# A change to a kernel

A Trainium2 kernel in raw Bass. Each change is traced through the code before it is run; then its result is given, and at the end why.

## The inputs

From the reference program:

~~~python
D_MODEL = 1024
BATCH = 1
SEQ = 256
DEPTH = 2
N_EVEN = (DEPTH + 1) // 2
N_ODD = DEPTH // 2
NORM_EPS = 1e-6
SSD_HEAD_DIM = 64
SSD_HEADS = 16
SSD_GROUPS = 2
SSD_HEADS_PER_GROUP = SSD_HEADS // SSD_GROUPS
SSD_STATE = 128
SSD_CHUNK = 128
CONV_WIDTH = 4
D_SSM = SSD_HEADS * SSD_HEAD_DIM
CONV_DIM = D_SSM + 2 * SSD_GROUPS * SSD_STATE
GLA_HEADS = 4
GLA_KEY_DIM = D_MODEL // 2
GLA_VAL_DIM = D_MODEL
GLA_HEAD_K = GLA_KEY_DIM // GLA_HEADS
GLA_HEAD_V = GLA_VAL_DIM // GLA_HEADS
GLA_GATE_RANK = 16
GLA_GATE_NORM = 16.0
GLA_CHUNK = 64
IN_SIZES = (D_SSM, CONV_DIM, SSD_HEADS, GLA_KEY_DIM, GLA_KEY_DIM, GLA_VAL_DIM, GLA_VAL_DIM, GLA_GATE_RANK)
IN_COLS = sum(IN_SIZES)
MIX_WIDTH = D_SSM + GLA_VAL_DIM
MLA_HEADS = 16
MLA_NOPE = 64
MLA_ROPE = 32
MLA_V = 64
MLA_Q_RANK = 384
MLA_KV_RANK = 256
ROPE_THETA = 10000.0
ATTN_BLOCK = 128
FFN_HIDDEN = -(-(8 * D_MODEL) // (3 * 256)) * 256
N_RET_HEADS = 4
RET_HEAD_DIM = 128
RET_WIDTH = N_RET_HEADS * RET_HEAD_DIM
def setup_inputs(seed=0):
    out = dict(first_inputs(seed))
    for name, value in second_inputs(seed + 1).items():
        if name != "x":
            out[name + "_2"] = value
    return out
def setup_inputs(seed=0):
    import zlib
    import numpy as np
    out = dict(_drawn_inputs(seed))
    spreads = {}
    factors = {'ssd_norm': 3.811,
     'gla_gk_b': 2.731,
     'gla_norm': 6.016,
     'mix_norm_odd': 8.0,
     'q_lora_norm': 8.0,
     'kv_lora_norm': 8.0,
     'q_nope_norm': 8.0,
     'q_rope_norm': 8.0,
     'k_nope_norm': 8.0,
     'k_rope_norm': 8.0,
     'ffn_norm': 2.72,
     'ret_norm_g_2': 31.237,
     'pool_scale_2': 22.693,
     'conv_b_pw1_2': 31.591,
     'conv_b_dw_2': 46.308,
     'conv_ln_g_2': 108.736,
     'conv_ln_b_2': 200.0,
     'conv_b_pw2_2': 200.0,
     'mixer_norm_g_2': 2.877,
     'ffn_norm_g_2': 8.0}
    for name, (base, spread) in spreads.items():
        noise = np.random.default_rng([zlib.crc32(name.encode()), seed]).standard_normal(out[name].shape)
        drawn = base * np.exp(spread * noise) if base else spread * noise
        out[name] = jnp.asarray(drawn.astype(out[name].dtype))
    for name, factor in factors.items():
        out[name] = (out[name] * factor).astype(out[name].dtype)
    return out
~~~

## The kernel

This version passes the check below. Parts that the changes do not touch are left out, as marked.

~~~python
from contextlib import ExitStack
import numpy as np
import concourse.bass as bass
from concourse import mybir
F32 = mybir.dt.float32
F32R = mybir.dt.float32r
I32 = mybir.dt.int32
U32 = mybir.dt.uint32
ALU = mybir.AluOpType
ACT = mybir.ActivationFunctionType
AX = mybir.AxisListType.X
P = 128
EPS = 1e-6
NR = 3
NH = 3
CH = 2048
# ... lines 17 to 26 left out
NCOL = _at
C0 = {"ident": (0, 128), "U": (128, 128), "gmask": (256, 128), "reset": (384, 256), "ones": (640, 128),
# ... lines 29 to 34 left out
def weight_plan():
    plan = [("w_in_s", 0, 8, 0, 32)]
    def stationary(w, c0, n):
        return [(w, 0, 8, c0 + 256 * j, 256) for j in range(n // 256)]
    def moving(w, c0, n):
        return [(w, 4 * k, 4, c0 + 512 * j, 512) for j in range(n // 512) for k in range(2)]
    def rows(w, n):
# ... lines 42 to 54 left out
    plan += rows("w_out", 8)[4:] + rows("w_out", 8)[:4] + ffn("0")
# ... lines 56 to 58 left out
    plan += rows("w_o", 4) + ffn("1")
    plan += moving("ret_w_in", 0, 2560) + rows("mix_w_out", 4)[2:] + rows("mix_w_out", 4)[:2] + ffn("2")
    plan += stationary("pw1", 0, 2048)
    plan += rows("pw2", 4) + ffn("3")
# ... lines 63 to 72 left out
STAGES = ("ssd", "ffn0", "mla", "ffn1", "ret", "ffn2", "conf", "ffn3", "end")
EARLY = {CHUNK["w_uq", 0]: CHUNK["up0", 3], CHUNK["w_uq", 1]: CHUNK["up0", 5], CHUNK["w_uq", 2]: CHUNK["up0", 7],
         CHUNK["w_ukv", 0]: CHUNK["up0", 9]}
RING = [n for n in range(len(PLAN)) if n not in EARLY]
PLACE = {n: i for i, n in enumerate(RING)}
ORDER = []
for _n in RING:
    ORDER += [_n] + [m for m, behind in EARLY.items() if behind == _n]
LOAD = {n: i for i, n in enumerate(ORDER)}
DIAG_LOADS = tuple(f"diag{i}" for i in range(5))
LOADS = DIAG_LOADS + ("x0", "x1", "ident", "c0", "cols", "w2", "c1", "c2", "pw", "pos", "rows", "fg")
class Tally:
    def __init__(self, sems):
        self.sems = sems
        self.value = {}
        self.again()
    def again(self):
        self.count = {}
        self.latest = {}
    def sig(self, key, *names, by=1):
        n = self.count.get(key, 0) + by
        self.count[key] = n
        for name in names:
            self.value[name] = (self.sems[key], n)
        self.latest[key.split(".")[0]] = (self.sems[key], n)
        return self.sems[key], by
    def at(self, name):
        return self.value.get(name, (None, 0))
# ... lines 101 to 129 left out
        self.arena, self.at = arena, 0
# ... lines 131 to 135 left out
def cut(ap, a, b=None):
    if b is None:
        return ap.rearrange("p (a b) -> p a b", a=a)
    return ap.rearrange("p (a b c) -> p a b c", a=a, b=b)
def bc(ap, shape, axis):
    return ap.unsqueeze(axis).to_broadcast(shape)
def f32(ap):
    return ap.bitcast(F32)
class SsdTiles:
    def __init__(self, arena):
        room = Room(arena)
        self.xbc = room(12 * 259, 12)
        self.xs = room(2048, 2)
        self.bt = room(256, 2)
        self.zs, self.gs, self.v = room(2048, 2), room(2048, 2), room(2048, 2)
        self.q, self.k, self.X, self.U = (room(1024) for _ in range(4))
        self.kend = room(1024, 2)
        self.S = room(1536, 2, 3)
# ... lines 154 to 159 stand in the diff
        small = room(32 * 14)
        self.w2 = room(512)
        a = 12 * 259 + 2304 + 2048
        self.acc = cut(arena[:, a:a + 3072], 12)
        self.xdt = cut(arena[:, 0:2048], 2)
        (self.dtr, self.nabs, self.u, self.w1, self.lw, self.dm, self.e0, self.dt, self.a, self.ea, self.acol,
         self.eac, self.dec) = [small[:, 32 * i:32 * i + 32] for i in range(13)]
class FfnTiles:
    def __init__(self, arena):
# ... lines 169 to 171 left out
        self.dg, self.rb = arena[:, 3072:3328], arena[:, 3328:3584]
        self.rb2 = bc(self.rb, [P, 2, 256], 1)
class MlaTiles:
    def __init__(self, arena):
        room = Room(arena)
        self.c1 = room(NC1)
# ... lines 178 to 190 left out
        self.maskadd = self.c1[:, 0:256]
        self.cos, self.sin = cut(self.c1[:, 256:288], 2), cut(self.c1[:, 288:320], 2)
        self.cosq, self.sinq = room(64, 2), room(64, 2)
        self.swap = self.o[:, 0, :].rearrange("p (t h e) -> p t h e", t=2, h=16)
class RetTiles:
    def __init__(self, arena):
        room = Room(arena)
        self.c2 = room(NC2)
# ... lines 199 to 204 left out
        self.pw = room(512)
# ... lines 206 to 212 left out
    def cst(self, name):
        a, n = C2[name]
        return self.c2[:, a:a + n]
# ... lines 216 to 222 left out
class ConfTiles:
    def __init__(self, arena):
        room = Room(arena)
        self.rows = room(1024)
# ... lines 227 to 234 left out
        self.dg = cut(self.prod[:, 0, :], 2)
        self.diag = room(2048 * len(DIAG_LOADS), 16 * len(DIAG_LOADS))
# ... lines 237 to 242 left out
def build(nc, d_x, d_ws, d_cols, d_c0, d_c1, d_c2, d_gkw2, d_poolw, d_rows, d_pos, d_diag, d_out):
    ctx = ExitStack()
    with ctx:
        def sb(name, shape, dt=F32):
            return ctx.enter_context(nc.sbuf_tensor(name, shape, dt))
        raw = sb("raw", [P, NR, CH])
        whi = sb("whi", [P, NH, CH], F32R)
        wlo = sb("wlo", [P, NH, CH], F32R)
        both = sb("both", [P, SLOTS, 512], F32R)
        ahi, alo = both[:, :, 0:256], both[:, :, 256:512]
        xt = sb("xt", [P, 2, 1024])
        cols = sb("cols", [P, NCOL])
        c0 = sb("c0", [P, NC0])
        st = sb("st", [P, 256])
# ... lines 257 to 266 left out
        keys += ["act.hi", "dve.lo"] + [f"sp.raw{i}" for i in range(NR)] + [f"sp.{n}" for n in LOADS] + ["sp.out"]
        tally = Tally({k: ctx.enter_context(nc.semaphore("s_" + k.replace(".", "_"))) for k in keys})
        sig, at, last = tally.sig, tally.at, tally.last
        spots = {}
        ssd, ffn, mla, ret, conf = (T(arena) for T in (SsdTiles, FfnTiles, MlaTiles, RetTiles, ConfTiles))
        final_g = arena[:, 6144:7168]
        final_x = cut(arena[:, 4096:6144], 2)
        ones = c0[:, C0["ones"][0]:C0["ones"][0] + 128]
        ident = c0[:, 0:128]
        UM = c0[:, C0["U"][0]:C0["U"][0] + 128]
        gmask = c0[:, C0["gmask"][0]:C0["gmask"][0] + 128].bitcast(U32)
        reset = c0[:, C0["reset"][0]:C0["reset"][0] + 256]
        mhalf = st[:, 128:129]
        eps = c0[:, C0["eps"][0]:C0["eps"][0] + 1]
        sc = 96.0 ** -0.5
        mx, sums = st[:, 32:64], st[:, 64:96]
        def col(name, i=0, n=1, parts=P):
            a = COLS[name][0] + i
            return cols[0:parts, a:a + n]
# ... lines 286 to 293 left out
        def raw_part(n):
            return raw[:, LOAD[n] % NR, 0:width(n)]
        def split_parts(n):
            if n in EARLY:
                return early[n]
            i = PLACE[n] % NH
            return whi[:, i, 0:width(n)], wlo[:, i, 0:width(n)]
        def sp_load(e, name, dst, src):
            e.dma_start(dst, src).then_inc(*sig(f"sp.{name}", f"in.{name}", by=16))
        def sp_program(e):
# ... lines 304 to 313 stand in the diff
                if n == CHUNK["w_o", 0]:
                    e.wait_ge(*at("x2.11"))
                    sp_load(e, "c1", mla.c1[:, :], d_c1)
                if n == CHUNK["ret_w_in", 0] + 4:
                    e.wait_ge(*at("x4.11"))
                    sp_load(e, "c2", ret.c2[:, :], d_c2)
                    sp_load(e, "pw", ret.pw, d_poolw)
                    sp_load(e, "pos", ret.pi, d_pos)
                for i in range(len(DIAG_LOADS)):
                    if n == CHUNK["gate2", 3 + i]:
                        if i == 0:
                            e.wait_ge(*at("x5.11"))
                        sp_load(e, DIAG_LOADS[i], conf.diag[:, 16 * i:16 * i + 16, :], d_diag[i].rearrange("p (a b) -> p a b", a=16))
                if n == CHUNK["pw1", 0] + 4:
                    e.wait_ge(*at("x6.11"))
                    sp_load(e, "rows", conf.rows, d_rows[:, 0:1024])
                if n == CHUNK["gate3", 6] + 4:
                    e.wait_ge(*at("x7.11"))
                    sp_load(e, "fg", final_g, d_rows[:, 1024:2048])
                e.wait_ge(*at(f"lo{ORDER[p - NR]}"))
                if n == 4:
                    e.wait_ge(*at("lo1.b"))
                e.dma_start(raw[:, p % NR, 0:width(n)], d_ws[n, :, 0:width(n)]).then_inc(
                    *sig(f"sp.raw{p % NR}", f"raw{n}", by=16))
            for t in range(2):
                e.wait_ge(*at(f"end.{t}"))
                e.dma_start(d_out[0, t * P:(t + 1) * P, :], final_x[:, t, :]).then_inc(
                    *sig("sp.out", f"out.{t}", by=16))
            e.wait_ge(*at("out.1"))
        def pe_program(e):
            ring = Ring(spots)
            def claim(name, b=None, keep=False):
                b, gone = ring.take(name, b, keep)
                if gone:
                    e.wait_ge(*at(gone))
                return banks[b]
# ... lines 350 to 357 left out
            def tr(out, a):
                k = a.shape[0]
                return e.transpose(out, a, ident[0:k, 0:k])
            def stationary(key, n, b, done, first=None, mid=None):
                wh, wl = weights(n)
                for i in range(2):
                    if mid and i == 1:
                        mid()
                    for k in range(8):
                        if n == 1 and i == 0 and k == 4:
                            e.wait_ge(*at("lo1.b"))
# ... lines 369 to 386 left out
            def moving(key, n, bs, ncols, k0, done=None, first=None, mid=None, at_k=2):
                wh, wl = weights(n)
                kk = PLAN[n][2]
                for k in range(kk):
# ... lines 391 to 394 left out
                    for t in range(2):
                        m = mm3(bs[t][:, 0:ncols], ahi[:, k0 + k, 128 * t:128 * t + 128],
# ... lines 397 to 401 left out
            def rows_out(key, s, n, bs, slots, ready, first, final, mid=None):
                wh, wl = weights(n)
                for i, (t, c) in enumerate(((0, 0), (1, 0), (0, 1), (1, 1)) if mid else ((0, 0), (0, 1), (1, 0), (1, 1))):
                    if mid and i == 3:
                        mid()
                    for k, slot in enumerate(slots):
                        if i == 0:
                            e.wait_ge(*at(ready[k]))
                        m = mm3(bs[2 * t + c][:, :], ahi[:, slot, 128 * t:128 * t + 128],
# ... lines 411 to 415 left out
            def turn_half(key, s, c):
                for t in range(2):
                    e.wait_ge(*at(xname(s, t, c)))
                for j in range(4 * c, 4 * c + 4):
                    if j % 2 == 0:
                        b = claim(f"xT{s}.{j // 2}", (j // 2) if s % 2 or not c else j // 2 + 2)
                    for t in range(2):
                        o = 256 * (j % 2) + 128 * t
                        m = tr(b[:, o:o + 128], xt[:, t, 128 * j:128 * j + 128])
                    if j % 2:
                        m.then_inc(*sig(key, f"xT{s}.{j // 2}"))
            def opened(key, n, names, done, s):
                wh, wl = weights(n)
                for k0 in (0, 4):
                    for i in range(2):
# ... lines 431 to 433 left out
                        for k in range(k0, k0 + 4):
                            fs = slice(128 * i, 128 * i + 128)
                            if i == 0:
                                e.wait_ge(*at(f"xlo{s}.{k}"))
                            e.matmul(b[:, :], wh[:, k, fs], both[:, k, :], start=k == 0, stop=k == 7,
                                     skip_group_check=True)
                            m = e.matmul(b[:, 256:512], wl[:, k, fs], ahi[:, k, :], start=False, stop=k == 7,
# ... lines 441 to 456 stand in the diff
                    if ready:
                        e.wait_ge(*at(ready))
                    m2 = min(2, count - j)
                    for i in range(m2):
                        for t in range(2):
                            m = tr(b[:, 256 * i + 128 * t:256 * i + 128 * t + 128], srcs(t, j + i))
                    m.then_inc(*sig(key, f"{name}.{j // 2}"))
            def ssd_stage():
                key, T = "pe.ssd", ssd
# ... lines 466 to 473 stand in the diff
                    for k in range(8):
                        m = mm3(b[0:32, 0:256], wh[:, k, :], wl[:, k, :], ahi[:, k, :], alo[:, k, :], k == 0, k == 7)
                    m.then_inc(*sig(key, "small", "done0"))
                def turn_xs(t, c):
                    b = claim(f"xs{t}{c}")
                    e.wait_ge(*at("conv2"))
                    for i in range(4):
                        m = tr(b[:, 128 * i:128 * i + 128], T.xbc[:, 4 * c + i, 3 + 128 * t:131 + 128 * t])
# ... lines 482 to 496 left out
                def outputs(n):
# ... lines 498 to 502 left out
                    for i in range(4):
                        h = 8 * g + 4 * hh + i
                        m = e.matmul(yb[:, 64 * (4 * hh + i):64 * (4 * hh + i) + 64],
                                     T.M[:, n % 3, 128 * i:128 * i + 128], T.xdt[:, c, 64 * h:64 * h + 64],
# ... lines 507 to 522 left out
                def kend_turn():
                    for t in range(2):
                        b = claim(f"ke{t}")
                        e.wait_ge(*at("ke"))
                        for h in range(4):
                            m = tr(b[:, 128 * h:128 * h + 128], T.U[:, 256 * h + 128 * t:256 * h + 128 * t + 128])
# ... lines 529 to 537 left out
                def states(h):
# ... lines 539 to 543 left out
                    for c in (0, 2, 1):
                        rows = slice(64 * (c % 2), 64 * (c % 2) + 64)
                        m = e.matmul(bb[c % 2][:, 256 * (c // 2):256 * (c // 2) + 256],
                                     T.kend[rows, c // 2, 128 * h:128 * h + 128], T.v[rows, c // 2, vs], start=True,
                                     stop=True)
                    m.then_inc(*sig(key, f"st{h}"))
                def head(h, spot=None):
# ... lines 551 to 554 left out
                    for t in range(2):
                        e.matmul(b[:, 256 * t:256 * t + 256], T.sT[:, 512 * t + 128 * h:512 * t + 128 * h + 128],
                                 T.v[:, t, vs], start=True, stop=True, skip_group_check=True)
                        for c in (2 * t, 2 * t + 1):
                            if c:
                                r0 = 64 * (c % 2)
                                m = e.matmul(b[r0:r0 + 64, 256 * t:256 * t + 256],
# ... lines 562 to 564 left out
                for j in range(6):
                    stationary(key, 1 + j, claim(f"cv{j}"), f"cv{j}", None if j else 0, None if j else small)
                    if j == 0:
                        b = claim("glT")
                        e.wait_ge(*at("gl"))
                        for t in range(2):
                            m = tr(b[:, 32 * t:32 * t + 32], T.glT[0:32, 128 * t:128 * t + 128])
                        m.then_inc(*sig(key, "glT"))
                    if j == 2:
                        gb = [claim("gk0"), claim("gk1")]
                        e.wait_ge(*at("in.w2"))
                        for h in range(4):
                            m = e.matmul(gb[h // 2][:, 256 * (h % 2):256 * (h % 2) + 256],
                                         T.w2[0:16, 128 * h:128 * h + 128], T.glT[0:16, :], start=True, stop=True)
                        m.then_inc(*sig(key, "gk"))
                    if j == 4:
                        b = claim("acol")
                        e.wait_ge(*at("a"))
                        e.wait_ge(*at("in.c0"))
# ... lines 584 to 596 left out
                for c in range(2):
                    bs = [claim(f"v{c}.{t}") for t in range(2)]
# ... lines 599 to 602 left out
                def turn(j):
                    kt = 2 * j if j < 4 else 2 * (j - 4)
                    src = T.gs if j < 4 else T.zs
                    turn_slots(key, f"ot{j}", lambda t, i: src[:, t, 128 * (kt + i):128 * (kt + i) + 128], 2,
                               f"yg{j}" if j < 4 else ("ys" if j == 4 else None), j if j < 2 else None)
                for c in range(4):
                    bs = [claim(f"gz{c}.{t}") for t in range(2)]
# ... lines 610 to 638 left out
                bs = open_out(0)
# ... lines 640 to 646 left out
            def ffn_stage(f):
                s, key = 2 * f + 1, f"pe.ffn{f}"
                def rstd_rows():
                    b = claim(f"f{f}.rb", 4)
                    e.wait_ge(*at(f"f{f}.dg"))
                    e.matmul(b[:, 0:256], ones, ffn.dg, start=True, stop=True).then_inc(*sig(key, f"f{f}.rbm"))
                following = (lambda: turn_half(("pe.mla", "pe.ret")[f], s + 1, 0)) if f < 2 else None
                for j in range(12):
# ... lines 655 to 661 left out
                    if j == 1:
                        bs = open_out(s)
# ... lines 664 to 668 left out
            def mla_stage():
# ... lines 670 to 672 left out
                bs = [claim(f"dq0.{t}", 2 + t) for t in range(2)]
                moving(key, n0, bs, 512, 0, None, 2, lambda: turn_half(key, 2, 1))
                moving(key, n0 + 1, bs, 512, 4, "dqm0", 2)
                bs = [claim(f"dq1.{t}") for t in range(2)]
# ... lines 677 to 756 left out
                bs = open_out(2)
# ... lines 758 to 765 left out
            def ret_stage():
# ... lines 767 to 808 left out
                for i in range(5):
                    bs = [claim(f"rp{i}.{t}", None if i else 2 + t) for t in range(2)]
# ... lines 811 to 832 left out
                for i in range(4):
                    b = claim(f"pw{i}")
                    e.wait_ge(*at(f"yT{i}"))
                    if i == 0:
                        e.wait_ge(*at("in.pw"))
                    e.matmul(b[:, 0:256], T.pw[:, 128 * i:128 * i + 128], T.yT[:, i, :], start=True,
                             stop=True).then_inc(*sig(key, f"pwm{i}"))
                bs = open_out(4)
# ... lines 841 to 849 left out
            def conf_stage():
# ... lines 851 to 894 left out
                def turned(t):
                    for c in range(4):
                        b = claim(f"xT6.{t}{c}", ((0, 1, 2, 3), (6, 7, 0, 1))[t][c])
                        e.wait_ge(*at(f"dg6.{t}"))
                        for j in range(2):
                            m = e.matmul(b[:, 128 * j:128 * j + 128], xt[:, t, 256 * c + 128 * j:256 * c + 128 * j + 128],
                                         T.dg[:, t, :], start=True, stop=True)
                        m.then_inc(*sig(key, f"xT6.{t}{c}"))
                def first_chunk(n):
                    wh, wl = weights(n)
                    bs = [claim(f"p1.0.{i}", 4 + i) for i in range(2)]
                    for t in range(2):
                        s = slice(128 * t, 128 * t + 128)
                        for k in range(8):
# ... lines 909 to 911 left out
                            for i in range(2):
                                fs = slice(128 * i, 128 * i + 128)
                                e.matmul(cut(bs[i], 2)[:, :, s], wh[:, k, fs], cut(both[:, k, :], 2)[:, :, s], start=k == 0,
                                         stop=k == 7, skip_group_check=True)
                                m = e.matmul(bs[i][:, 256 + 128 * t:384 + 128 * t], wl[:, k, fs], ahi[:, k, s], start=False,
# ... lines 917 to 954 left out
        def act_program(e):
            def hi(n):
                if n >= len(PLAN):
                    return
                e.wait_ge(*at(f"raw{n}"))
                if n not in EARLY and PLACE[n] >= NH:
                    e.wait_ge(*at(f"done{RING[PLACE[n] - NH]}"))
                e.activation(split_parts(n)[0], raw_part(n), ACT.Copy).then_inc(*sig("act.hi", f"hi{n}"))
            def run(key, name, out, a, func, **kw):
                e.activation(out, a, func, **kw).then_inc(*sig(key, *([name] if name else [])))
            def own():
                e.wait_ge(*last("act"))
            def squares(key, s, t, c, spot):
                e.wait_ge(*at(xname(s, t, c)))
                i = 2 * t + c
                run(key, f"sq{s}.{t}{c}", banks[spot][:, :], xt[:, t, half(c)], ACT.Square, accum_out=st[:, i:i + 1])
                if s:
                    tally.value[f"out{s - 1}.{t}{c}.gone"] = at(f"sq{s}.{t}{c}")
            def fill_x(key, s, gname, g0, part=range(4)):
                for i in part:
                    e.wait_ge(*at(f"xT{s}.{i}"))
                    for j in range(2):
                        k = 2 * i + j
                        run(key, f"xhi{s}.{k}", ahi[:, k, :], bank(f"xT{s}.{i}")[:, 256 * j:256 * j + 256], ACT.Copy,
                            scale=col(gname, g0 + k))
            def opening(key, s, gname, g0, n):
# ... lines 981 to 983 left out
                hi(n)
# ... lines 985 to 987 left out
            def fill(key, turned, slots, names, gains, free=None):
                e.wait_ge(*at(turned))
                if free is not None:
                    e.wait_ge(*at(f"done{free}"))
                for j, slot in enumerate(slots):
                    kw = {} if gains[j] is None else {"scale": gains[j]}
                    run(key, names[j], ahi[:, slot, :], bank(turned)[:, 256 * j:256 * j + 256], ACT.Copy, **kw)
            def ssd_stage():
                key, T = "act.ssd", ssd
# ... lines 997 to 1008 stand in the diff
                    run(key, f"e{n}", T.M[:, n % 3, :], T.M[:, n % 3, :], ACT.Exp)
                def pv_copy(g):
                    e.wait_ge(*at(f"pvm{g}"))
                    run(key, f"pv{g}", T.pv[:, g, :], bank(f"pv{g}")[:, :], ACT.Copy)
                    tally.value[f"pv{g}.gone"] = at(f"pv{g}")
                def head_squares(h):
                    e.wait_ge(*at(f"o{h}"))
                    for t in range(2):
# ... lines 1017 to 1019 left out
                        run(key, f"osq{h}", T.X[:, 0:256], bank(f"o{h}")[:, 256 * t:256 * t + 256], ACT.Square,
                            accum_out=st[:, i:i + 1])
                for j in range(6):
                    hi(3 + j)
# ... lines 1024 to 1027 left out
                    run(key, None, T.xbc[:, 2 * j:2 * j + 2, 3:259], cut(b[:, :], 2), ACT.Copy)
                    for i in range(2):
                        ft = 2 * j + i
                        run(key, f"acc{ft}", T.acc[:, ft, :], b[:, 256 * i:256 * i + 256], ACT.Identity,
                            scale=col("conv_w", 36 + ft), bias=col("conv_b", ft))
# ... lines 1033 to 1054 left out
                for i, dst in enumerate((T.k, T.k, T.q, T.q)):
                    hi(9 + i)
                    e.wait_ge(*at(f"kq{i}"))
                    run(key, f"kq{i}.gone", dst[:, half(i % 2)], bank(f"kq{i}")[:, :], ACT.Copy)
# ... lines 1059 to 1063 left out
                    else:
                        for c in range(2):
                            e.wait_ge(*at(f"xsT{i - 2}{c}"))
                            run(key, f"xs{i - 2}{c}.gone", T.xs[:, i - 2, half(c)], bank(f"xs{i - 2}{c}")[:, :],
                                ACT.Copy)
                    if i == 3:
                        e.wait_ge(*at("btT"))
                        run(key, "bt", T.bt[:, :, :], cut(bank("bt")[:, 0:256], 2), ACT.Copy)
                        tally.value["bt.gone"] = at("bt")
                for c in range(2):
                    hi(13 + 2 * c)
                    if c == 0:
                        e.wait_ge(*at("cum"))
                        run(key, "g1", T.U, T.X, ACT.Exp, scale=1.0 / 16)
                    else:
                        exps(1)
                        e.wait_ge(*at("Uend"))
                        run(key, "g3", T.U, T.U, ACT.Exp, scale=1.0 / 16)
                        run(key, "g2", T.X, T.X, ACT.Exp, scale=-1.0 / 16)
                    hi(14 + 2 * c)
                    e.wait_ge(*at(f"vm{c}"))
                    for t in range(2):
                        run(key, f"v{c}.{t}.gone", T.v[:, t, half(c)], bank(f"v{c}.{t}")[:, :], ACT.Copy)
# ... lines 1087 to 1095 left out
                for c in range(4):
                    hi(17 + 2 * c)
                    if c < 3:
                        exps(2 * c + 3)
                    if c == 0:
                        for t in range(2):
                            e.wait_ge(*at(f"keT{t}"))
                            run(key, f"kend{t}", T.kend[:, t, :], bank(f"ke{t}")[:, :], ACT.Copy)
# ... lines 1104 to 1109 left out
                    hi(18 + 2 * c)
# ... lines 1111 to 1174 left out
            def mla_stage():
# ... lines 1176 to 1182 left out
                for t in range(2):
                    e.wait_ge(*at(f"r2.{t}"))
                    run(key, f"dq0.{t}.gone", T.cq[:, t, 0:512], bank(f"dq0.{t}")[:, :], ACT.Copy,
                        scale=st[:, 4 + t:5 + t])
# ... lines 1187 to 1192 left out
                for t in range(2):
                    run(key, f"dq1.{t}.gone", T.cq[:, t, 512:672], bank(f"dq1.{t}")[:, 0:160], ACT.Copy,
                        scale=st[:, 4 + t:5 + t])
# ... lines 1196 to 1223 left out
                def turn_heads(hp):
                    e.wait_ge(*at(f"qT{hp}"))
                    run(key, f"qh{hp}", T.qT[0:96, 2 * hp:2 * hp + 2, :], cut(bank(f"qt{hp}")[0:96, :], 2), ACT.Copy,
                        scale=col("qfull", 0, 1, 96))
# ... lines 1228 to 1323 left out
            def conf_stage():
                key, T = "act.conf", conf
                def rounded(t, a, b):
                    for k in range(a, b):
                        e.wait_ge(*at(f"xT6.{t}{k // 2}"))
                        run(key, f"xhi6.{k}.{t}", ahi[:, k, 128 * t:128 * t + 128],
                            bank(f"xT6.{t}{k // 2}")[:, 128 * (k % 2):128 * (k % 2) + 128], ACT.Copy,
                            scale=col("mixer_norm_g", 8 + k))
# ... lines 1332 to 1336 left out
                def products(ft, a, b):
                    for i in range(a, min(b, ON_POOL[ft])):
                        w = 1 + ON_DVE[ft] + i
                        if i == 0:
                            if ft >= 3:
                                e.wait_ge(*at(f"part.gone{ft - 3}"))
                            run(key, f"part{ft}", T.part[:, ft % 3, :], T.up[:, ft, w:w + 256], ACT.Copy,
                                scale=col("w_dw", 8 * w + ft))
# ... lines 1345 to 1347 left out
                        run(key, f"prod{made[0]}", T.prod[:, made[0] % NX, :], T.up[:, ft, w:w + 256], ACT.Copy,
                            scale=col("w_dw", 8 * w + ft))
# ... lines 1350 to 1360 left out
                def first_tap(ft):
                    e.wait_ge(*at(f"up{ft}"))
                    e.wait_ge(*at(f"acc{ft - 3}.gone" if ft >= 3 else "sq6.11"))
                    run(key, f"tap0.{ft}", bank(f"acc{ft}")[:, 0:256], T.up[:, ft, 0:256], ACT.Identity,
                        scale=col("w_dw", ft), bias=col("b_dw", ft))
                for p in range(8):
                    if p:
                        gate(p - 1)
                    hi(CHUNK["pw1", p] + 2)
# ... lines 1370 to 1378 left out
                hi(CHUNK["pw2", 2])
                def turn(t):
                    s = slice(128 * t, 128 * t + 128)
                    for ft in range(8):
                        e.wait_ge(*at(f"ctm{t}{ft // 4}"))
                        run(key, f"cz{ft}.{t}", T.cv[:, ft, s], bank(f"ct{t}{ft // 4}")[:, 128 * (ft % 4):128 * (ft % 4) + 128],
                            ACT.Silu, scale=col("ln_g", ft), bias=col("ln_b", ft))
                        if ft:
                            e.wait_ge(*at(f"cz{ft - 1}.{t}"))
                            run(key, f"chi{ft - 1}.{t}", ahi[:, ft - 1, s], T.cv[:, ft - 1, s], ACT.Copy)
# ... lines 1389 to 1391 left out
                    run(key, f"chi7.{t}", ahi[:, 7, s], T.cv[:, 7, s], ACT.Copy)
                turn(0)
                turn(1)
                hi(CHUNK["pw2", 3])
                hi(CHUNK["pw2", 3] + 1)
# ... lines 1397 to 1405 left out
        def dve_program(e):
            def own():
                e.wait_ge(*last("dve"))
            def lo(n, a=0, b=None):
# ... lines 1410 to 1412 left out
                e.wait_ge(*at(f"hi{n}"))
                h, l = split_parts(n)
                e.tensor_tensor(l[:, a:b], raw_part(n)[:, a:b], f32(h[:, a:b]), ALU.subtract).then_inc(
                    *sig("dve.lo", f"lo{n}"))
            def tt(key, names, out, a, b, op):
                e.tensor_tensor(out, a, b, op).then_inc(*sig(key, *names))
            def ts(key, names, out, a, s1, op0, s2=None, op1=None):
                if op1 is None:
                    e.tensor_scalar(out, a, s1, None, op0).then_inc(*sig(key, *names))
                else:
                    e.tensor_scalar(out, a, s1, s2, op0, op1).then_inc(*sig(key, *names))
            def stt(key, names, out, a, s, b, op0, op1):
                e.scalar_tensor_tensor(out=out, in0=a, scalar=s, in1=b, op0=op0, op1=op1).then_inc(*sig(key, *names))
            def copy(key, names, out, a):
                e.tensor_copy(out, a).then_inc(*sig(key, *names))
            def recip(key, names, a):
                e.reciprocal(a, a).then_inc(*sig(key, *names))
            def sum_squares(key, s, t):
                e.wait_ge(*at(f"sq{s}.{t}1"))
                tt(key, [f"ss{s}.{t}"], st[:, 4 + t:5 + t], st[:, 2 * t:2 * t + 1], st[:, 2 * t + 1:2 * t + 2], ALU.add)
            def fill_x(key, s, gname, g0, part=range(8)):
                for k in part:
                    i, j = k // 2, k % 2
                    e.wait_ge(*at(f"xhi{s}.{2 * i + 1}"))
                    stt(key, [f"xlo{s}.{k}"] + ([f"xT{s}.{i}.gone"] if j else []), alo[:, k, :],
                        bank(f"xT{s}.{i}")[:, 256 * j:256 * j + 256], col(gname, g0 + k), f32(ahi[:, k, :]), ALU.mult,
                        ALU.subtract)
            def fill(key, turned, slots, his, los, gains):
                for j, slot in enumerate(slots):
                    names = [los[j]] + ([turned + ".gone"] if j == len(slots) - 1 else [])
                    src = bank(turned)[:, 256 * j:256 * j + 256]
                    e.wait_ge(*at(his[-1]))
                    if gains[j] is None:
                        tt(key, names, alo[:, slot, :], src, f32(ahi[:, slot, :]), ALU.subtract)
                    else:
                        stt(key, names, alo[:, slot, :], src, gains[j], f32(ahi[:, slot, :]), ALU.mult, ALU.subtract)
            def residual(key, s, t, part=range(2)):
                for c in part:
                    e.wait_ge(*at(f"sum{s}.{t}{c}"))
                    v = xt[:, t, half(c)]
# ... lines 1453 to 1460 left out
                fill_x(key, s, gname, g0, range(4, 8))
                for t in range(2):
                    sum_squares(key, s, t)
                if s % 2:
                    lo(n, 1024, 2048)
            def ssd_stage():
                key, T = "dve.ssd", ssd
# ... lines 1468 to 1478 stand in the diff
                e.wait_ge(*at("in.cols"))
                fill_x(key, 0, "mix_norm_even", 0)
                lo(2)
                e.wait_ge(*at("in.c0"))
                e.wait_ge(*at("small"))
                copy(key, ["gl", "small.gone"], T.glT[0:32, :], bank("small")[0:32, 0:256])
                def conv(j):
# ... lines 1486 to 1490 left out
                def decays(n):
# ... lines 1492 to 1496 left out
                    for i in range(4):
                        h = 16 * c + 8 * g + 4 * hh + i
                        ts(key, [f"d{n}", f"dec{n}.gone"], T.M[:, n % 3, 128 * i:128 * i + 128],
                           bank(f"dec{n}")[:, 128 * i:128 * i + 128], T.acol[:, h:h + 1], ALU.subtract, 0.0, ALU.min)
                def masked(n):
                    c, g, hh = SSD_UNITS[n]
                    m = T.M[:, n % 3, :]
# ... lines 1504 to 1529 left out
                def states(h):
                    s_ = T.S[:, h % 2]
                    e.wait_ge(*at(f"st{h}"))
# ... lines 1533 to 1535 left out
                    copy(key, [], s_[:, 0, :], bank(f"stA{h}")[:, 0:256])
# ... lines 1537 to 1542 left out
                def head(h):
# ... lines 1544 to 1546 left out
                    for t in range(2):
                        i = 12 + 2 * h + t
                        stt(key, [f"yg{h}", f"o{h}.gone"], T.gs[:, t, vs], bank(f"o{h}")[:, 256 * t:256 * t + 256],
                            st[:, i:i + 1], T.gs[:, t, vs], ALU.mult, ALU.mult)
                for j in range(6):
# ... lines 1552 to 1560 left out
                    if j == 1:
                        e.wait_ge(*at("u"))
                        ts(key, ["w1"], T.w1, T.u, 1.0, ALU.add)
                        own()
                        ts(key, [], T.dm, T.w1, 1.0, ALU.subtract)
                        own()
                        ts(key, [], T.e0, T.dm, 0.0, ALU.is_equal)
# ... lines 1568 to 1745 left out
            def mla_stage():
# ... lines 1747 to 1749 left out
                e.wait_ge(*at("in.c1"))
# ... lines 1751 to 1850 left out
            def ret_stage():
# ... lines 1852 to 1873 left out
                def rotate(src, rot, t, name):
                    s4, r4 = cut(src[:, t, :], 4), cut(rot[:, t, :], 4)
                    x1, x2 = s4[:, :, 0:64], s4[:, :, 64:128]
# ... lines 1877 to 1888 left out
                for i in range(5):
                    n = CHUNK["ret_w_in", 2 * i]
                    lo(n + 2)
                    if i == 0:
                        e.wait_ge(*at("in.pos"))
                        e.wait_ge(*at("in.c2"))
# ... lines 1895 to 1962 left out
            def conf_stage():
# ... lines 1964 to 2018 left out
                def normal(t, c):
                    e.wait_ge(*at(f"cr{t}"))
                    ts(key, [f"ln{t}{c}.gone", f"dn{t}{c}"], T.dn[:, t, half(c)], bank(f"ln{t}{c}")[:, :],
                       T.mv[:, 2 * t:2 * t + 1], ALU.subtract, T.mv[:, 2 * t + 1:2 * t + 2], ALU.mult)
                def losses(t, fts):
                    for ft in fts:
                        s = slice(128 * t, 128 * t + 128)
                        e.wait_ge(*at(f"chi{ft}.{t}"))
                        tt(key, [f"clo{ft}.{t}"], alo[:, ft, s], T.cv[:, ft, s], f32(ahi[:, ft, s]), ALU.subtract)
# ... lines 2028 to 2066 left out
                e.wait_ge(*at("in.rows"))
                for t in range(2):
                    tt(key, [], xt[:, t, :], xt[:, t, :], T.rows, ALU.add)
# ... lines 2070 to 2081 left out
            e.wait_ge(*at("in.fg"))
            for t in range(2):
                e.wait_ge(*at(f"r8.{t}"))
                stt("dve.end", [f"end.{t}"], final_x[:, t, :], xt[:, t, :], st[:, 4 + t:5 + t], final_g, ALU.mult, ALU.mult)
        def pool_program(e):
            e.memset(mhalf, -0.5).then_inc(*sig("pool.ssd"))
            def own():
                e.wait_ge(*last("pool"))
            def tt(key, names, out, a, b, op):
                e.tensor_tensor(out, a, b, op).then_inc(*sig(key, *names))
# ... lines 2092 to 2097 left out
            def rstd_x(key, s):
                for t in range(2):
                    e.wait_ge(*at(f"ss{s}.{t}"))
                    rstd(key, f"r{s}.{t}", st[:, 4 + t:5 + t], 1024)
            def rope(key, x1, x2, tab, ra, rb, name):
                cg1, sg2, cg2, sg1 = tab
                tt(key, [], ra, x2, sg2, ALU.mult)
                tt(key, [], rb, x1, sg1, ALU.mult)
                own()
                tt(key, [], x1, x1, cg1, ALU.mult)
                tt(key, [], x2, x2, cg2, ALU.mult)
                own()
                tt(key, [], x1, x1, ra, ALU.subtract)
                tt(key, [name], x2, x2, rb, ALU.add)
# ... lines 2112 to 2121 stand in the diff
                    e.wait_ge(*at(f"osq{h}"))
                    rstd(key, f"rh{h}", st[:, 12 + 2 * h:14 + 2 * h], 256)
                e.wait_ge(*at("zsq"))
                rstd(key, "rz", st[:, 8:12], 512)
            def mla_stage():
                key, T = "pool.mla", mla
                rstd_x(key, 2)
                e.wait_ge(*at("qsq"))
                rstd(key, "mla.rq", st[:, 8:10], 384)
                e.wait_ge(*at("ksq"))
                rstd(key, "mla.rkv", st[:, 10:12], 256)
                rstd(key, "mla.rk", st[:, 12:14], 32)
# ... lines 2134 to 2151 left out
            def rstd_both(f):
                s = 2 * f + 1
                e.wait_ge(*at(f"ss{s}.1"))
                rstd(f"pool.ffn{f}", f"r{s}", st[:, 4:6], 1024)
# ... lines 2156 to 2203 left out
def shape_constants():
    i = np.arange(P)
    c0 = np.zeros((P, NC0), np.float32)
    c0[:, 0:128] = np.eye(P)
    c0[:, 128:256] = i[:, None] <= i[None, :]
    c0[:, 256:384] = (i[:, None] <= i[None, :]) & (i[:, None] // 64 == i[None, :] // 64)
    c0[:, 384:640] = (np.arange(256) % 64 != 0)[None, :]
    c0[:, 640:768] = 1.0
    c0[:, 768] = EPS
    c1 = np.zeros((P, NC1), np.float32)
    c1[:, 128:256] = np.where(i[None, :] <= i[:, None], 0.0, -1e30)
    inv = (1.0 / (np.float32(10000.0) ** (np.arange(0, 32, 2, dtype=np.float32) / np.float32(32)))).astype(np.float32)
    ang = (np.arange(256, dtype=np.float32)[:, None] * inv[None, :]).astype(np.float32).astype(np.float64)
    c1[:, 256:288] = np.cos(ang).reshape(2, P, 16).transpose(1, 0, 2).reshape(P, 32)
    c1[:, 288:320] = np.sin(ang).reshape(2, P, 16).transpose(1, 0, 2).reshape(P, 32)
    c2 = np.zeros((P, NC2), np.float32)
    lg = np.log1p(-(2.0 ** (-5.0 - np.arange(4))))
    rel = i[None, :] - i[:, None]
    for h in range(4):
        c2[:, 128 * h:128 * h + 128] = np.where(rel >= 0, np.exp(lg[h] * np.maximum(rel, 0)), 0.0) * 128.0 ** -0.5
        c2[:, 512 + h] = np.exp(lg[h] * (127.0 - i)) * 128.0 ** -0.5
        c2[:, 516 + h] = np.exp(lg[h] * (i + 1.0))
# ... lines 2226 to 2234 left out
def pack_inputs(a):
# ... lines 2236 to 2246 left out
    for i in range(4):
        src = ("w_gate", "w_up", "w_down") if i < 2 else ("ffn_w_gate_2", "ffn_w_up_2", "ffn_w_down_2")
# ... lines 2249 to 2251 left out
    for n, (name, k0, kn, c0, cn) in enumerate(PLAN):
        part = w[name][128 * k0:128 * (k0 + kn), c0:c0 + cn].reshape(kn, P, cn)
        ws[n, :, 0:kn * cn] = part.transpose(1, 0, 2).reshape(P, kn * cn)
    cols = np.zeros((P, NCOL), np.float32)
# ... lines 2256 to 2278 left out
    for name, key in (("qfull", "q_nope_norm"), ("kfull", "k_nope_norm")):
# ... lines 2280 to 2284 left out
    rows = np.zeros((P, 2048), np.float32)
# ... lines 2286 to 2294 left out
    c0, c1, c2 = shape_constants()
# ... lines 2296 to 2314 left out
~~~

## The check

Each version is built for the chip and then run in the instruction-level simulator with its race detector on. The run must end, and the outputs must be finite and agree with the reference within bounds. A version can fail by a data race, a semaphore race, a deadlock, NaN or inf, wrong values, a read of memory that it has not written, or a refusal by the build. The simulator fills memory that was never written with NaN and refuses most reads of bytes that still belong to an earlier tile.

## Change 1, to the kernel above

~~~diff
--- before.py
+++ after.py
@@ -154,6 +154,7 @@
         self.sT = room(1024)
         self.xdte = room(1024)
         self.M = room(1536, 3)
+        self.dg = cut(self.M[:, 1, 0:256], 2)
         self.pv = room(1024, 2)
         self.cb4 = room(128)
         self.glT = room(256)
@@ -304,10 +305,12 @@
             for t in range(2):
                 sp_load(e, f"x{t}", xt[:, t, :], d_x[0, t * P:(t + 1) * P, :])
             sp_load(e, "ident", ident, d_c0[:, 0:128])
-            for n in (1, 0, 2):
+            for a in (0, 1024):
+                e.dma_start(raw[:, 1, a:a + 1024], d_ws[1, :, a:a + 1024]).then_inc(
+                    *sig("sp.raw1", "raw1" if a else "raw1.a", by=16))
+            sp_load(e, "cols", cols[:, :], d_cols)
+            for n in (0, 2):
                 e.dma_start(raw[:, n, 0:width(n)], d_ws[n, :, 0:width(n)]).then_inc(*sig(f"sp.raw{n}", f"raw{n}", by=16))
-                if n == 1:
-                    sp_load(e, "cols", cols[:, :], d_cols)
             sp_load(e, "c0", c0[:, 128:NC0], d_c0[:, 128:NC0])
             sp_load(e, "w2", ssd.w2[0:16, :], d_gkw2)
             for p, n in enumerate(ORDER[3:], 3):
@@ -441,16 +444,6 @@
                                          skip_group_check=True)
                         if k0:
                             m.then_inc(*sig(key, f"{done}.{i}", *([f"done{n}"] if i else [])))
-            def turn_x(key, s, src, ready):
-                bs = [claim(f"xT{s}.{i}") for i in range(4)]
-                for t in range(2):
-                    for c in range(2):
-                        e.wait_ge(*at(ready(t, c)))
-                        for j in range(4 * c, 4 * c + 4):
-                            o = 256 * (j % 2) + 128 * t
-                            m = tr(bs[j // 2][:, o:o + 128], src[:, t, 128 * j:128 * j + 128])
-                            if t == 1 and j % 2:
-                                m.then_inc(*sig(key, f"xT{s}.{j // 2}"))
             def turn_slots(key, name, srcs, count, ready, spot=None):
                 for j in range(0, count, 2):
                     b = claim(f"{name}.{j // 2}", spot)
@@ -466,8 +459,14 @@
                 e.wait_ge(*at("zeros"))
                 for _ in range(9):
                     e.matmul(banks[7][:, 0:256], T.M[:, 0, 0:128], T.M[:, 0, 0:256], start=True, stop=True)
-                e.wait_ge(*at("in.ident"))
-                turn_x(key, 0, T.zs, lambda t, c: f"ssd.xn{t}{c}")
+                bs = [claim(f"xT0.{i}") for i in range(4)]
+                for t in range(2):
+                    e.wait_ge(*at(f"dg0.{t}"))
+                    for k in range(8):
+                        o = 256 * (k % 2) + 128 * t
+                        m = e.matmul(bs[k // 2][:, o:o + 128], xt[:, t, 128 * k:128 * k + 128], T.dg[:, t, :], start=True, stop=True)
+                        if t and k % 2:
+                            m.then_inc(*sig(key, f"xT0.{k // 2}"))
                 def small():
                     b = claim("small")
                     wh, wl = weights(0)
@@ -997,12 +996,11 @@
                 for t in range(2):
                     for c in range(2):
                         squares(key, 0, t, c, 2 * t + c)
-                for t in range(2):
-                    e.wait_ge(*at(f"r0.{t}"))
-                    run(key, f"ssd.xn{t}0", T.zs[:, t, 0:512], xt[:, t, 0:512], ACT.Copy, scale=st[:, 4 + t:5 + t])
-                hi(0)
+                e.wait_ge(*at("raw1"))
+                e.activation(whi[:, 1, 1024:2048], raw[:, 1, 1024:2048], ACT.Copy).then_inc(*sig("act.hi", "hi1.b"))
                 e.wait_ge(*at("in.cols"))
                 fill_x(key, 0, "mix_norm_even", 0)
+                hi(0)
                 hi(2)
                 def exps(n):
                     e.wait_ge(*at(f"d{n}"))
@@ -1468,11 +1466,12 @@
                 e.memset(T.M[:, 0, 0:256], 0.0).then_inc(*sig(key, "zeros"))
                 for t in range(2):
                     sum_squares(key, 0, t)
+                e.wait_ge(*at("in.ident"))
                 for t in range(2):
                     e.wait_ge(*at(f"r0.{t}"))
-                    ts(key, [f"ssd.xn{t}1"], T.zs[:, t, 512:1024], xt[:, t, 512:1024], st[:, 4 + t:5 + t], ALU.mult)
-                e.wait_ge(*at("raw1"))
-                copy(key, ["hi1"], whi[:, 1, :], raw[:, 1, :])
+                    ts(key, [f"dg0.{t}"], T.dg[:, t, :], ident, st[:, 4 + t:5 + t], ALU.mult)
+                e.wait_ge(*at("raw1.a"))
+                copy(key, [], whi[:, 1, 0:1024], raw[:, 1, 0:1024])
                 own()
                 e.tensor_tensor(wlo[:, 1, 0:1024], raw[:, 1, 0:1024], f32(whi[:, 1, 0:1024]), ALU.subtract).then_inc(
                     *sig("dve.lo", "lo1"))
@@ -2112,10 +2111,10 @@
             def ssd_stage():
                 key, T = "pool.ssd", ssd
                 rstd_x(key, 0)
+                e.wait_ge(*at("hi1.b"))
+                tt(key, ["lo1.b"], wlo[:, 1, 1024:2048], raw[:, 1, 1024:2048], f32(whi[:, 1, 1024:2048]), ALU.subtract)
                 e.wait_ge(*at("hi0"))
                 tt(key, ["lo0"], wlo[:, 0, 0:256], raw[:, 0, 0:256], f32(whi[:, 0, 0:256]), ALU.subtract)
-                e.wait_ge(*at("hi1"))
-                tt(key, ["lo1.b"], wlo[:, 1, 1024:2048], raw[:, 1, 1024:2048], f32(whi[:, 1, 1024:2048]), ALU.subtract)
                 e.memset(T.xbc[:, :, 0:3], 0.0).then_inc(*sig(key, "zpad"))
                 e.memset(T.sT[:, :], 0.0).then_inc(*sig(key, "zsT"))
                 for h in range(4):
~~~

### Trace

1. The hunks, in order.
   - `SsdTiles`: new `self.dg`, a view of `M[:, 1, 0:256]` cut to [P, 2, 128]; no allocation.
   - SP: chunk 1 now arrives as two DMAs into `raw[:, 1, 0:1024]` and `raw[:, 1, 1024:2048]`, both on `sp.raw1`. `cols` follows, then chunks 0 and 2.
   - PE: `turn_x` is removed. `xT0.*` becomes matmuls of `xt` against `T.dg`, waiting on `dg0.t`; the `in.ident` wait goes.
   - ACT: the `ssd.xn{t}0` copies go, `hi1.b` rounds the upper half of chunk 1, and `hi(0)` moves behind `fill_x`.
   - DVE: `in.ident` and `dg0.t` are added, and the `raw1` copy becomes a half copy behind `raw1.a`.
   - Pool: `lo1.b` moves ahead of `lo0` and waits on `hi1.b`.

2. The view `dg`. `self.M = room(1536, 3)` gives three slots of 512 floats, so slot 1 columns 0 to 255 are in bounds. The warm-up memset and matmuls use slot 0 only, so they do not overlap. Could slot 1 be overwritten by `decays(1)` too early? DVE issues that after `fill_x`, which waits on `xhi0.7`. That activation waits on `xT0.3`, the last matmul that reads `dg`. MATMULs complete in program order, so all 16 reads are over.

3. The split load, with numbers. At SP the loop runs twice:
   - a = 0: `sig("sp.raw1", "raw1.a", by=16)`, count 16, so `raw1.a` means `sp.raw1 >= 16`.
   - a = 1024: `sig("sp.raw1", "raw1", by=16)`, count 32, so `raw1` means `sp.raw1 >= 32`.

   No wait stands between the two `dma_start` calls, so both are in flight together.

4. Can `sp.raw1 >= 16` hold while the first half has not landed? DVE does `e.wait_ge(*at("raw1.a"))` and then `copy(key, [], whi[:, 1, 0:1024], raw[:, 1, 0:1024])`. The DMA page of the Trainium skill says that a DMA increments from up to 16 engines that finish independently. It adds that two DMAs in flight on one semaphore can let the earlier one's threshold pass with the later one's increments. With 128 partitions each DMA uses k = 16. For example, 12 increments from the first and 4 from the second make 16, while four engines of the first still owe their partitions.
   Does the shared SP queue close this? On one SDMA engine the increment is ordered after that engine's earlier writes, but engine A may finish both its shares while engine B has finished neither. The count 16 is then ambiguous. No other wait on DVE covers it: `in.ident`, `r0.t` and `sq0.*` concern other DMAs. DVE never waits for `raw1` at 32 before this copy. The wait can be met by different increments, and the copy may read stale or unwritten bytes of `raw`.

5. Other waits on that semaphore. ACT waits for `raw1`, 32, the full sum of both, so it is sound. Chunk 4 uses the same ring slot (4 % 3 = 1) and brings the count to 48. SP issues it only after `lo1` and `lo1.b`, so its increments cannot fill either earlier count. In the old code each value of `sp.raw1` had one DMA in flight. `sp.out` has two in flight, but the only printed wait on it is `out.1`, the full 32. The fault is confined to `raw1.a`.

6. PSUM banks under the new transposes. ACT squares write `banks[2 * t + c]`, banks 0 to 3. The PE's t = 0 pass now writes all of `bs[0]` to `bs[3]` after only `dg0.0`. Could it meet the t = 1 squares in banks 2 and 3, if the claims give those? DVE runs `sum_squares` for t = 0 and t = 1 before either `dg` instruction, and the second waits on `sq0.11`. Hence `dg0.0` already implies that every square has finished. That DVE order settles the question for t = 0, and t = 1 follows.

7. The matmul groups. For t = 0, k = 0 writes columns 0 to 127 and k = 1 columns 256 to 383; t = 1 writes 128 to 255 and 384 to 511. Each is a single start and stop matmul on disjoint columns. A later start clears bits, not data, and nothing accumulates afterwards. The signals for `xT0.0` to `xT0.3` come at t = 1 with k odd, after both t.
   The product is `xt.T @ diag(r)`, [128, 128], the same normalised transpose as before. Both operands are SBUF float32 and the output is PSUM.

8. Operand readiness. `ident` is read by DVE after `in.ident`. The later PE transposes get it through `dg0.t`, which DVE signals after that wait. `xt` was loaded before the squares, whose wait is `xname(s, t, c)`; its definition is left out, but the squares read the same bytes. `st[:, 4 + t:5 + t]` is waited for through `r0.t`.

9. Chunk 1 halves. DVE writes `whi` columns 0 to 1023, `own()` waits for its copy, and then it makes `lo1`. ACT writes 1024 to 2047 and signals `hi1.b` on `act.hi` as count 1. Pool waits for that and writes `wlo` for `lo1.b`. The PE waits for `lo1.b` at k == 4, which is column 4 * 256 = 1024, so the upper half is ready through Pool. SP also waits for `lo1.b` before the chunk 4 load overwrites `raw[:, 1]`. The name `hi1` no longer exists. Its printed waiter is gone too; an unseen one cannot be judged here.

10. Deadlock. ACT: squares, `raw1`, `hi1.b`, `fill_x` (needs `xT0`), `hi0`, `hi2`. PE `xT0` needs only `dg0`, which needs squares, DVE sums and Pool `rstd_x`. Pool's `lo0` now waits for `hi0` behind `fill_x`, and none of those predecessors needs `lo0`. PE needs `lo0` only in `small()`, after `xT0`. SP's chunk 3 load waits for `lo0`, which no step above needs in return. The chain has no cycle.

11. Weighing. The transposes, bank use, tile reuse and engine order close with printed lines. The fault is the `raw1.a` wait at 16, with two unordered DMAs incrementing `sp.raw1`. It exists on every schedule as an ambiguous wait, whereas an actual stale read depends on timing. It is met at DVE's half copy, before any output. The forecast is a semaphore race there.

Verdict before the run: it fails with a semaphore race (chance of passing: 6 in 100).

### Result

The version failed with a semaphore race.

~~~text
SemaphoreRace: DVE (I-8329) waits for semaphore $139 s_sp_raw1 >= 16, which can be met by SP (I-56) (incremented it to 16) and also by SP (I-57) (incremented it to 32): on hardware the wait may pass after either.
~~~

## Trying a fix

Steps 3 and 4 found this fault. DVE I-8329 is the `raw1.a` wait, `s_sp_raw1 >= 16`; SP I-56 and I-57 are the two half loads, reaching 16 and 32. The first half needs its own semaphore; `sp.out` is awaited only in full.

~~~diff
--- before.py
+++ after.py
@@ -266,5 +266,5 @@
         banks = [ctx.enter_context(nc.psum_tensor(f"pb{i}", [P, 512], F32)) for i in range(8)]
         keys = [f"{e}.{s}" for e in ("pe", "act", "dve", "pool") for s in STAGES]
-        keys += ["act.hi", "dve.lo"] + [f"sp.raw{i}" for i in range(NR)] + [f"sp.{n}" for n in LOADS] + ["sp.out"]
+        keys += ["act.hi", "dve.lo"] + [f"sp.raw{i}" for i in range(NR)] + [f"sp.{n}" for n in LOADS] + ["sp.out", "sp.raw1a"]
         tally = Tally({k: ctx.enter_context(nc.semaphore("s_" + k.replace(".", "_"))) for k in keys})
         sig, at, last = tally.sig, tally.at, tally.last
@@ -308,5 +308,5 @@
             for a in (0, 1024):
                 e.dma_start(raw[:, 1, a:a + 1024], d_ws[1, :, a:a + 1024]).then_inc(
-                    *sig("sp.raw1", "raw1" if a else "raw1.a", by=16))
+                    *sig("sp.raw1" if a else "sp.raw1a", "raw1" if a else "raw1.a", by=16))
             sp_load(e, "cols", cols[:, :], d_cols)
             for n in (0, 2):
~~~

Each half now has one load on its semaphore at 16. ACT's `raw1` wait covers the upper half, which is all that ACT reads, and Pool follows through `hi1.b`. Chunk 4 brings `sp.raw1` to 32 after `lo1` and `lo1.b`, so after both waits. The cost is one semaphore more. The remaining risk is a left-out reader that needs `hi1` or takes `raw1` for the whole chunk; no printed line does, so a pass is likely. Chance of passing: 88 in 100.

The patched version passed the check.

The run confirms the separate semaphore, on the simulator only, as the patched version was not run on a chip. The patch cures the fault: both halves still load together, and the new Pool order and the diagonal matmuls stay. It gives up one more semaphore and no overlap. The pass also shows that no left-out line needed `hi1`. The other hunks were run only together.

## Why change 1 failed

The rule comes from the message, and the Trainium skill's DMA page gives the mechanism: a wait for a count is sound only if no increment outside that count can help to meet it. The second load's increments are ordered neither after DVE's wait nor after the first load's. Before the change, one load filled the whole of chunk 1, so `raw1` was a full sum with nothing else in flight on that semaphore.

A chip could be harmed too: the page reports stale partitions from this pattern on trn2. For this kernel that is not run.

The trace in hindsight. The forecast was right. Step 4 decided it, by refusing to let the shared SP queue order the two completions; its split of 12 and 4 increments does sum to 16. Steps 3 and 5 have the counts 16, 32 and 48 as the code gives them. Step 8 leaned on `xname`, whose definition is left out, and step 9 left open an unseen waiter for `hi1`. The patched version keeps the diagonal matmuls, the bank use and the new Pool order, so its pass settles the doubts of steps 2, 6, 7 and 10, and that of step 9, for the simulator only.

To carry over. When two DMAs raise the same semaphore, as the halves of a split load do here, check whether the second one's increments are ordered after the first one's or after the wait for the first one's count. If they are ordered after neither, a wait for the first one's count does not show that its data has landed, even when both come from one queue.
